# A change to a kernel

A Trainium2 kernel in raw Bass. Each change is traced through the code before it is run; then its result is given, and at the end why.

## The inputs

From the reference program:

~~~python
D_MODEL = 1024
BATCH = 1
SEQ = 1024
DEPTH = 1
CHUNK = 64
Q_BLOCK = 128
D_MIX = D_MODEL
GLA_WIDTH = D_MIX // 2
GLA_HEADS = 4
GLA_DV = GLA_WIDTH // GLA_HEADS
GLA_DK = GLA_DV // 2
GLA_LOWRANK = 16
GLA_TAU = 16.0
DIFF_WIDTH = D_MIX - GLA_WIDTH
DIFF_HEADS = 4
DIFF_DV = DIFF_WIDTH // DIFF_HEADS
DIFF_DQK = DIFF_DV // 2
ROPE_DIM = DIFF_DQK // 4
ROPE_THETA = 500000.0
MEM_LEN = 256
CROSS_HEADS = 4
CROSS_DH = D_MODEL // CROSS_HEADS
EPS = 1e-6
GLA_QK = GLA_HEADS * GLA_DK
DIFF_QK = DIFF_HEADS * 2 * DIFF_DQK
IN_SPLITS = (GLA_QK, GLA_QK, GLA_WIDTH, GLA_WIDTH, GLA_LOWRANK,
             DIFF_QK, DIFF_QK, DIFF_WIDTH, DIFF_WIDTH)
D_IN = 2 * GLA_QK + 2 * GLA_WIDTH + GLA_LOWRANK + 2 * DIFF_QK + 2 * DIFF_WIDTH
kernel_name = "hybrid_gla_diffattn_parallel_heads"
_drawn_inputs = setup_inputs
def setup_inputs(seed: int = 0) -> dict:
    key = jax.random.key(seed)
    ks = jax.random.split(key, 24)
    f32 = jnp.float32
    nrm = lambda k, shape, scale: jax.random.normal(k, shape, f32) * scale
    x = jax.random.normal(ks[0], (BATCH, SEQ, D_MODEL), f32)
    mem = jax.random.normal(ks[1], (BATCH, MEM_LEN, D_MODEL), f32)
    start = jax.random.randint(ks[2], (BATCH, 1), 0, 1024, dtype=jnp.int32)
    positions = (start + jnp.arange(SEQ, dtype=jnp.int32)[None, :]).astype(jnp.int32)
    return {
        "x": x,
        "mem": mem,
        "positions": positions,
        "norm_mix_w": 1.0 + nrm(ks[3], (DEPTH, D_MODEL), 0.02),
        "w_in": nrm(ks[4], (DEPTH, D_MODEL, D_IN), D_MODEL ** -0.5),
        "w_alpha2": nrm(ks[5], (DEPTH, GLA_LOWRANK, GLA_QK), GLA_LOWRANK ** -0.5),
        "b_alpha2": nrm(ks[6], (DEPTH, GLA_QK), 0.1),
        "gla_norm_w": 1.0 + nrm(ks[7], (DEPTH, GLA_DV), 0.02),
        "lam_q1": nrm(ks[8], (DEPTH, DIFF_DQK), 0.1),
        "lam_k1": nrm(ks[9], (DEPTH, DIFF_DQK), 0.1),
        "lam_q2": nrm(ks[10], (DEPTH, DIFF_DQK), 0.1),
        "lam_k2": nrm(ks[11], (DEPTH, DIFF_DQK), 0.1),
        "diff_norm_w": 1.0 + nrm(ks[12], (DEPTH, DIFF_DV), 0.02),
        "w_out": nrm(ks[13], (DEPTH, D_MIX, D_MODEL), D_MIX ** -0.5),
        "norm_cross_w": 1.0 + nrm(ks[14], (DEPTH, D_MODEL), 0.02),
        "norm_mem_w": 1.0 + nrm(ks[15], (DEPTH, D_MODEL), 0.02),
        "w_cq": nrm(ks[16], (DEPTH, D_MODEL, D_MODEL), D_MODEL ** -0.5),
        "w_ckv": nrm(ks[17], (DEPTH, D_MODEL, 2 * D_MODEL), D_MODEL ** -0.5),
        "w_co": nrm(ks[18], (DEPTH, D_MODEL, D_MODEL), D_MODEL ** -0.5),
        "final_norm_w": 1.0 + nrm(ks[19], (D_MODEL,), 0.02),
    }
def setup_inputs(seed=0):
    import zlib
    import numpy as np
    out = dict(_drawn_inputs(seed))
    spreads = {}
    factors = {'norm_mix_w': 3.011,
     'b_alpha2': 3.294,
     'gla_norm_w': 7.163,
     'lam_k1': 8.0,
     'lam_q2': 8.0,
     'diff_norm_w': 8.0,
     'norm_cross_w': 8.0,
     'norm_mem_w': 8.0,
     'final_norm_w': 2.838}
    for name, (base, spread) in spreads.items():
        noise = np.random.default_rng([zlib.crc32(name.encode()), seed]).standard_normal(out[name].shape)
        drawn = base * np.exp(spread * noise) if base else spread * noise
        out[name] = __import__('jax').numpy.asarray(drawn.astype(out[name].dtype))
    for name, factor in factors.items():
        out[name] = (out[name] * factor).astype(out[name].dtype)
    return out
~~~

## The kernel

This version passes the check below. Parts that the changes do not touch are left out, as marked.

~~~python
import math
from contextlib import ExitStack
import numpy as np
from concourse import mybir
F32 = mybir.dt.float32
F32R = mybir.dt.float32r
BF16 = mybir.dt.bfloat16
I32 = mybir.dt.int32
U32 = mybir.dt.uint32
ALU = mybir.AluOpType
ACT = mybir.ActivationFunctionType
AX = mybir.AxisListType
P = 128
S, D, M = 1024, 1024, 256
TT, KT, MT = S // P, D // P, M // P
EPS = 1e-6
CH = 64
GH, GDK, GDV, RANK = 4, 64, 128, 16
DH_N, DQK, DV = 4, 64, 128
XH, XD = 4, 256
ROPE, THETA = 16, 500000.0
LAM_INIT = 0.8 - 0.6 * math.exp(0.0)
NPAIR = GH // 2
NCH = S // CH
GLA_STEPS, DIFF_STEPS = NPAIR * TT, DH_N * TT
NEG = -1e30
C_GQ, C_GK, C_GV, C_GG, C_GA, C_DQ = 0, 256, 512, 1024, 1536, 1552
WC = 512
# ... lines 29 to 35 stand in the diff
    GROUPS += [("cq", 0), ("cq", 1), ("co", 0), ("co", 1)]
def group_stages():
    use = [[("G0", n, c) for n in range(2) for c in range(4)]]
    use += [[("proj", p * TT + t) for t in range(TT)] for p in range(NPAIR)]
    use += [[("proj", GLA_STEPS + h * TT + t) for t in range(TT)] for h in range(DH_N)]
    use += [[("K", 4 * g + c) for c in range(4)] for g in range(2)]
    use += [[("V", g, m) for m in range(MT)] for g in range(2)]
    use += [[("X", g, t) for t in range(TT)] for g in range(2)]
    for half in range(2):
        use += [[("Q", half, 2 * g + c // 2, c % 2) for c in range(4)] for g in range(2)]
# ... lines 46 to 52 stand in the diff
                plan.append(("sq", tiles[n]))
            if 1 <= n <= len(tiles):
# ... lines 55 to 69 stand in the diff
            plan.extend([("qk", s + 1), ("kdT", s + 1)])
# ... lines 71 to 130 stand in the diff
            plan.append(("C", half, 1, t))
            plan.append(("fin", 4 * half + t))
# ... lines 133 to 151 stand in the diff
NTH = {}
for _stage in PLAN:
    SEEN[_stage[0]] = SEEN.get(_stage[0], 0) + 1
    NTH[_stage] = SEEN[_stage[0]]
def at(kind, *which):
    return NTH[(kind, *which)]
def rings(kinds):
    out = {}
    for stage in PLAN:
        if stage[0] in kinds:
            out[stage] = len(out)
    return out
TR = rings({"TQK", "T", "MT", "HT", "PT"})
PJ = rings({"K", "V", "X", "Q", "O", "C"})
# ... lines 166 to 175 left out
def wait(eng, sem, value):
    if value > 0:
        eng.wait_ge(sem, value)
def build(nc, a, out):
    with ExitStack() as ctx:
        def sb(name, shape, dt=F32, stack=ctx):
            return stack.enter_context(nc.sbuf_tensor(name, shape, dt))
        def sem(name):
            return ctx.enter_context(nc.semaphore(name))
        bank0 = ctx.enter_context(nc.psum_tensor("bank0", [P, 512], F32))
        bank1 = ctx.enter_context(nc.psum_tensor("bank1", [P, 512], F32))
        wide = ctx.enter_context(nc.psum_tensor("banks2to5", [P, 4, 512], F32))
        bank6 = ctx.enter_context(nc.psum_tensor("bank6", [P, 512], F32))
        bank7 = ctx.enter_context(nc.psum_tensor("bank7", [P, 512], F32))
        banks = [bank0[:, :], bank1[:, :]] + [wide[:, j, :] for j in range(4)] + [bank6[:, :], bank7[:, :]]
        actT_hi = sb("actT_hi", [P, KT, S], F32R)
        actT_lo = sb("actT_lo", [P, KT, S], F32R)
# ... lines 193 to 195 left out
        ident = sb("ident", [P, P])
# ... lines 197 to 199 left out
        nw_mix = sb("nw_mix", [P, KT])
# ... lines 201 to 214 left out
        rs_x = sb("rs_x", [P, 2 * TT])
# ... lines 216 to 223 left out
        neg_maxs = sb("neg_maxs", [P, 2, 2])
        exp_sum = sb("exp_sum", [P, 2, 2])
        inv_sum = sb("inv_sum", [P, 1])
# ... lines 227 to 232 stand in the diff
        memT_hi = sb("memT_hi", [P, KT, M], F32R, part1)
        memT_lo = sb("memT_lo", [P, KT, M], F32R, part1)
        gate = sb("gate", [P, 512], F32, part1)
# ... lines 236 to 245 left out
        zone_a = ExitStack()
        stage_in = sb("stage_in", [P, NSTAGE, D], F32, zone_a)
        g_u = sb("g_u", [P, NPAIR, 512], F32, zone_a)
# ... lines 249 to 259 stand in the diff
        pos_i = sb("pos_i", [P, TT], I32, zone_a)
        pos_f = sb("pos_f", [P, TT], F32, zone_a)
        ang = sb("ang", [P, TT, ROPE // 2], F32, zone_a)
        ang_k = sb("ang_k", [P, TT, ROPE // 2], I32, zone_a)
# ... lines 264 to 290 left out
        x_res = sb("x_res", [P, TT, D])
# ... lines 292 to 296 left out
        cq_lo = sb("cq_lo", [P, 2, 512], F32R)
        cpT_hi = sb("cpT_hi", [P, MT, 512], F32R)
        cpT_lo = sb("cpT_lo", [P, MT, 512], F32R)
# ... lines 300 to 305 stand in the diff
        d_mixg = [sem(f"gla_mix_stored{j}") for j in range(2)]
        d_mixd = [sem(f"diff_mix_stored{j}") for j in range(4)]
        d_tile = [sem(f"mixed_tile_loaded{j}") for j in range(2)]
        d_xres = [sem(f"residual_loaded{j}") for j in range(TT)]
        d_fw = sem("final_weights_loaded")
        d_out = sem("out_stored")
        pool_c = sem("pool_consts")
        dve_c = sem("dve_consts")
        act_c = sem("act_consts")
        dve_step = sem("dve_step")
        act_step = sem("act_step")
# ... lines 317 to 323 stand in the diff
        g0_pe, g0_dve = sem("gqk_pe"), sem("gqk_done")
        prep_dve = sem("gla_zeros")
        qk_act, qk_dve = sem("gla_qk_hi"), sem("gla_qk_lo")
        kd_pe, kd_act, kd_dve = sem("kendT_pe"), sem("kendT_hi"), sem("kendT_lo")
        pj_pe, pj_act, pj_dve = sem("proj_pe"), sem("proj_act"), sem("proj_dve")
        sc_pe, sc_cp, sc_act, sc_dve = sem("gla_scores_pe"), sem("gla_masked"), sem("gla_scores_hi"), sem("gla_scores_lo")
        kv_pe, st_dve, st_act, stl_dve = sem("gla_kv_pe"), sem("state_ready"), sem("state_hi"), sem("state_lo")
        o_pe, o_act, o_dve, o_pool, of_dve = (sem(n) for n in (
            "gla_out_pe", "gla_out_squares", "gla_out_var", "gla_out_rsqrt", "gla_out_done"))
        ring_pe, ring_act, ring_dve = sem("turned_pe"), sem("turned_hi"), sem("turned_lo")
        s_pe, s_max, s_act, s_dve = sem("scores_pe"), sem("scores_max"), sem("scores_exp"), sem("maps_combined")
# ... lines 335 to 341 stand in the diff
        w_of = {n: a[n][0].rearrange("(k p) n -> k p n", p=P) for n in ("w_out", "w_cq", "w_ckv", "w_co")}
        def weight_tile(n):
            kind, *which = GROUPS[n // KT]
            k = n % KT
# ... lines 346 to 350 left out
            if kind == "diff":
                four = w_in[k, :, C_DQ:C_DQ + 2048].rearrange("p (j c) -> p j c", j=4)
# ... lines 353 to 363 left out
        def cols(t, n=1):
            return slice(t * P, (t + n) * P)
# ... lines 366 to 368 left out
        def ring_job(stage):
# ... lines 370 to 381 left out
            t, kk = w
# ... lines 383 to 385 left out
        def late_job(stage):
# ... lines 387 to 393 left out
            if kind == "Q":
                return cq_hi[:, w[2], :], cq_lo[:, w[2], :], ps, XD ** -0.5
            d = 2 * w[1] + w[2]
            return actT_hi[:, d, 512:1024], actT_lo[:, d, 512:1024], ps, None
# ... lines 398 to 404 stand in the diff
            def load_weight(n):
                if n < len(GROUPS) * KT:
                    src, _ = weight_tile(n)
                    dst = w_raw[:, n % NRAW, :]
                    if len(src.shape) == 3:
# ... lines 410 to 416 stand in the diff
                (nw_head[:, 0:1], a["gla_norm_w"][0].rearrange("(p o) -> p o", o=1)),
# ... lines 418 to 432 stand in the diff
                if kind == "tr" and w[1] == 1 and w[0] + NSTAGE < TT + MT:
                    sp.wait_ge(tr_pe, at("tr", w[0], 1))
                    load_input(w[0] + NSTAGE)
                elif kind == "w":
                    if w[0] + NRAW < len(GROUPS) * KT:
                        sp.wait_ge(w_dve, w[0] + 1)
                        load_weight(w[0] + NRAW)
                elif kind == "ofin":
                    s = w[0]
                    p, t = divmod(s, TT)
                    sp.wait_ge(of_dve, at("ofin", s))
                    sp.dma_start(mixed[cols(t), 256 * p:256 * p + 256],
                                 mix_out[:, 256 * (s % 2):256 * (s % 2) + 256]).then_inc(d_mixg[s % 2], 16)
                elif kind == "pvfin":
                    i = w[0]
                    h, t = divmod(i, TT)
                    sp.wait_ge(pf_dve, at("pvfin", i))
# ... lines 450 to 506 left out
        def _(act):
            steps = [0]
            def then_wait(ins):
                steps[0] += 1
                ins.then_inc(act_step, 1)
                act.wait_ge(act_step, steps[0])
# ... lines 513 to 519 left out
            def copy(dst, src, scale=1.0):
                return act.activation(dst, src, ACT.Copy, scale=scale)
            for stage in PLAN:
                kind, *w = stage
                if kind == "const":
                    act.wait_ge(dve_c, 2)
                    act.activation(sin2[:, :, :, :], ang2[:, :, :, :], ACT.Sin).then_inc(act_c, 1)
                    act.activation(lam_s[:, 2:4], lam_s[:, 0:2], ACT.Exp).then_inc(act_c, 1)
# ... lines 528 to 531 left out
                elif kind == "scale":
                    t = w[0]
                    act.wait_ge(rs_ok, at("sq", t))
                    copy(stage_in[:, t % NSTAGE, :], stage_in[:, t % NSTAGE, :],
                         rs_in[:, t:t + 1]).then_inc(scaled, 1)
                elif kind == "tr":
                    hi, _ = input_dest(*w)
                    act.wait_ge(tr_pe, at(*stage))
                    ps = banks[w[1]].rearrange("p (j c) -> p j c", j=4)
                    copy(hi, ps).then_inc(tr_act, 1)
                elif kind == "w":
                    n = w[0]
# ... lines 544 to 549 stand in the diff
                    _, scale = weight_tile(n)
                    copy(w_hi[:, n % NW, :], w_raw[:, n % NRAW, :],
                         1.0 if scale is None else scale).then_inc(w_act, 1)
                elif kind == "gate":
# ... lines 554 to 561 left out
                    then_wait(act.activation(g_l[:, :, :], g_u[:, :, :], ACT.Abs))
                    then_wait(act.activation(g_l[:, :, :], g_l[:, :, :], ACT.Exp, scale=-1.0))
                    act.activation(g_l[:, :, :], g_l[:, :, :], ACT.Ln, bias=1.0).then_inc(ls_act, 1)
                    c = slice(512 * n, 512 * n + 512)
                    act.wait_ge(gG_dve, n + 1)
                    act.activation(q_dec[:, :, c], g_l[:, :, :], ACT.Exp, scale=1.0 / 16).then_inc(ge_act, 1)
# ... lines 568 to 596 left out
                elif kind == "sc":
# ... lines 598 to 601 left out
                    copy(sc_hi[:, :, :], sc_f[:, :, :]).then_inc(sc_act, 1)
                elif kind == "kv":
                    s = w[0]
                    for n in new_states(s):
# ... lines 606 to 608 left out
                        copy(st_hi[:, n % 4, :], state[:, n % 2, :]).then_inc(st_act, 1)
# ... lines 610 to 614 left out
                elif kind == "proj":
                    s = w[0]
                    i = s - GLA_STEPS
                    act.wait_ge(pj_pe, s + 1)
                    if i >= 2:
# ... lines 620 to 629 stand in the diff
                elif kind in ("TQK", "T", "MT", "HT", "PT"):
                    act.wait_ge(ring_pe, TR[stage] + 1)
                    if stage == ("TQK", 0):
                        act.wait_ge(qk_dve, GLA_STEPS)
                        act.wait_ge(kd_pe, GLA_STEPS)
                    elif kind == "TQK":
                        act.wait_ge(s_pe, w[0])
                    elif stage == ("T", 0, 0):
                        act.wait_ge(of_dve, GLA_STEPS)
                    elif kind == "T":
                        act.wait_ge(pv_pe, w[0])
                    elif kind == "MT":
                        act.wait_ge(pj_pe, GLA_STEPS + DIFF_STEPS)
                    elif kind == "HT":
                        act.wait_ge(pr_pe, PJ[("X", 1, w[0])] + 1 if w[0] < 4 else PJ[("Q", 0, 3, 1)] + 1)
                    elif w[1] or w[0]:
                        prev = ("O", w[0], w[1] - 1, 1) if w[1] else ("O", 0, XH - 1, 1)
                        act.wait_ge(pr_pe, PJ[prev] + 1)
                    hi, _, ps = ring_job(stage)
                    copy(hi, ps).then_inc(ring_act, 1)
                elif kind == "S":
# ... lines 651 to 655 left out
                    for m in range(2):
                        last = act.activation(
                            prob[:, m, 0:n], wide[:, 2 * m:2 * m + 2, :].rearrange("p j c -> p (j c)")[:, 0:n],
                            ACT.Exp, scale=DQK ** -0.5, bias=neg_maxs[:, i % 2, m:m + 1],
                            accum_out=exp_sum[:, i % 2, m:m + 1])
# ... lines 661 to 665 left out
                elif kind in ("Ke", "V", "Q", "O"):
                    job = ("K", w[0]) if kind == "Ke" else stage
                    act.wait_ge(pr_pe, PJ[job] + 1)
                    if stage == ("Ke", 0):
                        act.wait_ge(pf_dve, DIFF_STEPS)
                    if stage == ("O", 0, 0, 0):
                        act.wait_ge(pr_pe, PJ[("X", 1, TT - 1)] + 1)
                    if stage == ("O", 1, 0, 0):
                        act.wait_ge(pr_pe, PJ[("C", 0, 1, 3)] + 1)
# ... lines 675 to 677 left out
                    hi, _, ps, scale = late_job(job)
                    copy(hi, ps, 1.0 if scale is None else scale).then_inc(pr_act, 1)
                elif kind == "nsq":
                    t = w[0]
# ... lines 682 to 708 stand in the diff
                    act.wait_ge(pr_dve, PJ[("C", t // 4, 1, t % 4)] + 1)
                    square(x_res[:, t, :], sq_x[:, TT + t:TT + t + 1], f_act, at("fin", t))
        @block.vector
        def _(dve):
            steps = [0]
            def then_wait(ins):
                steps[0] += 1
                ins.then_inc(dve_step, 1)
                dve.wait_ge(dve_step, steps[0])
            def lo_part(dst, src, hi, scale=None):
                if scale is None:
                    return dve.tensor_tensor(dst, src, hi.bitcast(F32), ALU.subtract)
                return dve.scalar_tensor_tensor(dst, src, scale, hi.bitcast(F32), ALU.mult, ALU.subtract)
            for stage in PLAN:
                kind, *w = stage
                if kind == "const":
# ... lines 725 to 749 left out
                    for op, by in ((ALU.is_gt, math.pi), (ALU.is_lt, -math.pi)):
                        then_wait(dve.tensor_scalar(ang_w[:, :, :, :], ang2[:, :, :, :], by, None, op))
                        then_wait(dve.scalar_tensor_tensor(ang2[:, :, :, :], ang_w[:, :, :, :], -2 * by,
                                                           ang2[:, :, :, :], ALU.mult, ALU.add))
                    dve.tensor_scalar(ang2[:, :, :, :], ang2[:, :, :, :], 3.1415925, -3.1415925,
                                      ALU.min, ALU.max).then_inc(dve_c, 1)
# ... lines 756 to 760 left out
                    dve.tensor_copy(rope_s[:, :, h:ROPE], sin2[:, 1, :, :]).then_inc(dve_c, 1)
                    dve.tensor_scalar(scale_out[:, 0:1], nw_head[:, 0:1], 0.5, None, ALU.mult)
                    dve.tensor_scalar(scale_out[:, 1:2], nw_head[:, 1:2], 0.5 * (1.0 - LAM_INIT), None,
                                      ALU.mult).then_inc(dve_c, 1)
                    dve.wait_ge(act_c, 2)
                    then_wait(dve.scalar_tensor_tensor(neg_lam[:, :], lam_s[:, 3:4], -LAM_INIT, lam_s[:, 2:3],
# ... lines 767 to 774 stand in the diff
                    dve.tensor_scalar(var_in[:, t:t + 1], sq_in[:, t:t + 1], 1.0 / D, EPS,
                                      ALU.mult, ALU.add).then_inc(var_ok, 1)
                elif kind == "tr":
                    hi, lo = input_dest(*w)
                    dve.wait_ge(tr_act, at(*stage))
                    lo_part(lo, banks[w[1]].rearrange("p (j c) -> p j c", j=4), hi).then_inc(tr_dve, 1)
                elif kind == "w":
                    n = w[0]
                    dve.wait_ge(w_act, n + 1)
                    _, scale = weight_tile(n)
                    lo_part(w_lo[:, n % NW, :], w_raw[:, n % NRAW, :], w_hi[:, n % NW, :],
# ... lines 786 to 796 stand in the diff
                    then_wait(dve.scalar_tensor_tensor(g_u[:, :, :], g_u[:, :, :], 0.0, g_l[:, :, :],
                                                       ALU.min, ALU.subtract))
                    for p in range(NPAIR):
# ... lines 800 to 810 left out
                elif kind == "G0e":
# ... lines 812 to 817 left out
                    if c < NPAIR:
                        dve.scalar_tensor_tensor(q_dec[:, c, t], ps, GDK ** -0.5, q_dec[:, c, t],
                                                 ALU.mult, ALU.mult).then_inc(g0_dve, 1)
                    else:
                        p = c - NPAIR
# ... lines 823 to 828 stand in the diff
                    dve.wait_ge(ga_pe, 2)
                    for b in (q_hi, q_lo):
                        dve.memset(b[:, :, 1:3, :].bitcast(F32), 0.0)
                    dve.memset(sc_f[:, :, :], 0.0).then_inc(prep_dve, 1)
                    dve.wait_ge(prep_dve, 1)
                elif kind == "qk":
# ... lines 835 to 839 left out
                    lo_part(k_lo[:, s % 2, :], k_inv[:, p, cols(t)], k_hi[:, s % 2, :]).then_inc(qk_dve, 1)
                elif kind == "kdT":
                    s = w[0]
                    dve.wait_ge(kd_act, s + 1)
                    lo_part(ke_lo[:, s % 2, :], bank1[:, 0:P], ke_hi[:, s % 2, :]).then_inc(kd_dve, 1)
# ... lines 845 to 955 left out
                elif kind in ("Ke", "V", "Q", "O"):
                    job = ("K", w[0]) if kind == "Ke" else stage
                    hi, lo, ps, scale = late_job(job)
                    dve.wait_ge(pr_act, SPLIT[stage] + 1)
                    lo_part(lo, ps, hi, scale).then_inc(pr_dve, 1)
                elif kind in ("X", "C"):
                    g, t = w[-2], w[-1] + (4 * w[0] if kind == "C" else 0)
                    dve.wait_ge(pr_pe, PJ[stage] + 1)
# ... lines 964 to 967 left out
                    dve.tensor_tensor(x_res[:, t, c], ps, x_res[:, t, c], ALU.add).then_inc(pr_dve, 1)
                elif kind == "nsq":
                    t = w[0]
                    dve.wait_ge(n_act, at("nsq", t))
                    dve.tensor_scalar(var_x[:, t:t + 1], sq_x[:, t:t + 1], 1.0 / D, EPS,
                                      ALU.mult, ALU.add).then_inc(n_dve, 1)
# ... lines 974 to 980 stand in the diff
                    pr = tile_a[:, :].rearrange("p (j c) -> p j c", c=M)
                    dve.tensor_tensor(pr, pr, x_inv[:, :].unsqueeze(2).to_broadcast([P, 4, M]),
                                      ALU.mult).then_inc(x_dve, 1)
                elif kind == "fin":
# ... lines 985 to 987 left out
                    dve.tensor_scalar(var_x[:, c], sq_x[:, c], 1.0 / D, EPS, ALU.mult, ALU.add).then_inc(f_dve, 1)
                    dve.wait_ge(d_fw, 16)
                    dve.wait_ge(f_pool, at("fin", t))
                    dve.scalar_tensor_tensor(x_res[:, t, :], x_res[:, t, :], rs_x[:, c], tile_b[:, :],
                                             ALU.mult, ALU.mult).then_inc(fo_dve, 1)
        @block.tensor
        def _(pe):
            def mm3(dst, l_hi, l_lo, r_hi, r_lo, start, stop):
                pe.matmul(dst, l_hi, r_hi, start=start, stop=False)
                pe.matmul(dst, l_hi, r_lo, start=False, stop=False)
                return pe.matmul(dst, l_lo, r_hi, start=False, stop=stop)
            def project(stage, dst, stationary, moving):
                g = GROUP_OF[stage]
                for k in range(KT):
                    n = g * KT + k
                    if stage in FIRST_USE:
                        pe.wait_ge(w_dve, n + 1)
                    slot = n % NW
                    l_hi, l_lo = stationary(k, slot)
                    r_hi, r_lo = moving(k, slot)
                    last = mm3(dst, l_hi, l_lo, r_hi, r_lo, k == 0, k == KT - 1)
                    if stage in LAST_USE:
                        last.then_inc(w_used, 1)
                return last
# ... lines 1012 to 1019 left out
            def activations(c):
                return lambda k, slot: (actT_hi[:, k, c], actT_lo[:, k, c])
            def memory_tokens(c):
                return lambda k, slot: (memT_hi[:, k, c], memT_lo[:, k, c])
            def late_bank(stage):
                wait(pe, pr_dve, PJ[stage] - 3)
                return banks[PJ_BANKS[PJ[stage] % 4]]
            def turn(stage, parts):
                wait(pe, ring_dve, TR[stage] - 1)
                ps = banks[6 + TR[stage] % 2]
                for j, src in enumerate(parts):
                    last = pe.transpose(ps[:, cols(j)], src, ident[:, :])
# ... lines 1032 to 1039 stand in the diff
                    wait(pe, tr_dve, at(*stage) - 2)
                    for j in range(4):
                        last = pe.transpose(banks[kk][:, cols(j)], stage_in[:, t % NSTAGE, cols(4 * kk + j)],
                                            ident[:, :])
                    last.then_inc(tr_pe, 1)
                elif kind == "ga":
                    n = w[0]
# ... lines 1047 to 1067 stand in the diff
                elif kind == "G0":
                    n, c = w
                    g0 = 4 * n + c
                    pe.wait_ge(tr_dve, at("tr", 4 * n + 3, 1))
                    wait(pe, g0_dve, g0 - 3)
                    last = project(stage, banks[4 + g0 % 4], weights(P * c), activations(slice(512 * n, 512 * n + 512)))
                    signal(last, stage, g0_pe)
                elif kind == "kdT":
                    s = w[0]
                    p, t = divmod(s, TT)
                    if s == 0:
                        pe.wait_ge(g0_dve, 8)
                        pe.wait_ge(tr_dve, at("tr", TT + 1, 1))
                    wait(pe, kd_dve, s)
                    pe.transpose(bank1[:, 0:P], k_end[:, p, cols(t)], ident[:, :]).then_inc(kd_pe, 1)
                elif kind == "proj":
                    s = w[0]
                    wait(pe, pj_dve, s)
                    last = project(stage, bank0[:, :], activations(cols(s % TT)),
                                   lambda k, slot: (w_hi[:, slot, :], w_lo[:, slot, :]))
                    signal(last, stage, pj_pe)
                elif kind == "sc":
                    s = w[0]
                    pe.wait_ge(qk_dve, s + 1)
                    wait(pe, sc_cp, s)
# ... lines 1093 to 1175 left out
                elif kind == "PV":
                    i = w[0]
                    t = i % TT
                    pe.wait_ge(ring_dve, TR[("T", i, t // 4)] + 1)
                    wait(pe, pf_dve, i)
                    if i == 0:
                        pe.wait_ge(kd_dve, GLA_STEPS)
                    for b in range(t + 1):
                        v = (i - t + b) % NV
                        last = mm3(bank1[:, 0:P], prT_hi[:, b, :], prT_lo[:, b, :],
                                   dv_hi[:, v, :], dv_lo[:, v, :], b == 0, b == t)
                    last.then_inc(pv_pe, 1)
                elif kind == "K":
# ... lines 1189 to 1194 stand in the diff
                    last = project(stage, ps[:, 0:M], weights(P * (w[0] % 4)), memory_tokens(slice(0, M)))
                    signal(last, stage, pr_pe)
                elif kind == "V":
                    last = project(stage, late_bank(stage), memory_tokens(cols(w[1])),
                                   lambda k, slot: (w_hi[:, slot, :], w_lo[:, slot, :]))
                    signal(last, stage, pr_pe)
                elif kind == "MT":
                    t, kk = w
                    pe.wait_ge(d_tile[t % 2], 16 * (t // 2 + 1))
                    turn(stage, [(tile_a, tile_b)[t % 2][:, cols(4 * kk + j)] for j in range(4)])
                elif kind == "X":
                    g, t = w
                    if g == 0:
                        pe.wait_ge(ring_dve, TR[("MT", t, 1)] + 1)
                    last = project(stage, late_bank(stage), activations(cols(t)),
                                   lambda k, slot: (w_hi[:, slot, :], w_lo[:, slot, :]))
# ... lines 1211 to 1218 stand in the diff
                    last = project(stage, late_bank(stage), weights(P * (2 * (h % 2) + d)),
                                   activations(slice(0, 512)))
                    signal(last, stage, pr_pe)
                elif kind == "SC":
                    half, h = w
                    pe.wait_ge(pr_dve, PJ[("Q", half, h, 1)] + 1)
                    wait(pe, x_act, at(*stage) - 1)
# ... lines 1226 to 1231 left out
                elif kind == "PT":
                    half, h, m = w
                    pe.wait_ge(x_dve, at("soft", half, h))
                    turn(stage, [tile_a[:, M * t + P * m:M * t + P * m + P] for t in range(4)])
                elif kind == "O":
                    half, h, d = w
                    pe.wait_ge(ring_dve, TR[("PT", half, h, 1)] + 1)
                    ps = late_bank(stage)
                    c = slice(XD * h + P * d, XD * h + P * d + P)
                    for m in range(MT):
                        last = mm3(ps, cv_hi[:, m, c], cv_lo[:, m, c], cpT_hi[:, m, :], cpT_lo[:, m, :],
                                   m == 0, m == MT - 1)
# ... lines 1244 to 1251 stand in the diff
         "lam_q2", "lam_k2", "diff_norm_w", "w_out", "norm_cross_w", "norm_mem_w", "w_cq", "w_ckv", "w_co",
         "final_norm_w"]
def kernel(**inputs):
# ... lines 1255 to 1267 left out
~~~

## The check

Each version is built for the chip and then run in the instruction-level simulator with its race detector on. The run must end, and the outputs must be finite and agree with the reference within bounds. A version can fail by a data race, a semaphore race, a deadlock, NaN or inf, wrong values, a read of memory that it has not written, or a refusal by the build. The simulator fills memory that was never written with NaN and refuses most reads of bytes that still belong to an earlier tile.

## Change 1, to the kernel above

~~~diff
--- before.py
+++ after.py
@@ -29,7 +29,7 @@
 NW = 13
 NRAW = 4
 NSTAGE = 4
-NV = 10
+NV = 11
 GROUPS = [("gqk",)] + [("gla", p) for p in range(NPAIR)] + [("diff", h) for h in range(DH_N)]
 GROUPS += [("ck", 0), ("ck", 1), ("cv", 0), ("cv", 1), ("out", 0), ("out", 1)]
 for _half in range(2):
@@ -46,7 +46,7 @@
         use += [[("C", half, g, t) for t in range(TT // 2)] for g in range(2)]
     return use
 def stages():
-    plan = [("const",)]
+    plan = []
     def load(tiles):
         for n in range(len(tiles) + 2):
             if n < len(tiles):
@@ -55,15 +55,19 @@
                 plan.append(("scale", tiles[n - 1]))
             if n >= 2:
                 plan.extend(("tr", tiles[n - 2], kk) for kk in range(2))
-    for n in range(2):
-        load(list(range(4 * n, 4 * n + 4)))
-        plan.extend([("ga", n), ("G0", n, 0), ("gaT", n), ("G0", n, 1), ("z", n), ("gate", n)])
-        plan.extend([("G0", n, 2), ("G0", n, 3)])
-        if n == 1:
-            load([TT, TT + 1])
-        plan.extend(("G0e", n, c) for c in range(4))
+                if tiles[n - 2] == 0:
+                    plan.append(("const",))
+    load([0, 1, 2, 3])
+    plan.extend([("ga", 0), ("G0", 0, 0), ("z", 0), ("G0", 0, 1), ("gate", 0)])
+    load([4, 5, 6, 7])
+    plan.extend([("G0", 0, 2), ("G0", 0, 3)])
+    plan.extend(("G0e", 0, c) for c in range(4))
+    plan.extend([("ga", 1), ("G0", 1, 0), ("z", 1), ("G0", 1, 1), ("gate", 1)])
+    load([TT, TT + 1])
+    plan.extend([("G0", 1, 2), ("G0", 1, 3)])
+    plan.extend(("G0e", 1, c) for c in range(4))
     plan.append(("glaprep",))
-    plan.extend([("qk", 0), ("kdT", 0), ("proj", 0)])
+    plan.extend([("proj", 0), ("qk", 0), ("kdT", 0)])
     for s in range(GLA_STEPS):
         plan.extend([("sc", s), ("kv", s)])
         if s + 1 < GLA_STEPS:
@@ -71,60 +75,53 @@
         if s:
             plan.append(("ofin", s - 1))
         plan.extend([("proj", s + 1), ("o", s)])
-    plan.extend([("ofin", GLA_STEPS - 1), ("proj", GLA_STEPS + 1), ("TQK", 0)])
+    plan.extend([("proj", GLA_STEPS + 1), ("ofin", GLA_STEPS - 1), ("TQK", 0)])
     for i in range(DIFF_STEPS):
         plan.append(("S", i))
-        if i:
-            plan.append(("PV", i - 1))
+        if i >= 2:
+            plan.append(("pvfin", i - 2))
         if i + 1 < DIFF_STEPS:
             plan.append(("TQK", i + 1))
         plan.append(("comb", i))
-        if i:
-            plan.append(("pvfin", i - 1))
         if i + 2 < DIFF_STEPS:
             plan.append(("proj", GLA_STEPS + i + 2))
         if i == DIFF_STEPS - 1:
-            break
+            plan.append(("K", 0))
+        if i:
+            plan.append(("PV", i - 1))
         plan.extend(("T", i, g) for g in range(i % TT // 4 + 1))
     last = DIFF_STEPS - 1
-    plan.extend([("K", 0), ("K", 1), ("T", last, 0), ("T", last, 1), ("K", 2)])
-    plan.extend([("PV", last), ("pvfin", last), ("K", 3), ("Ke", 0), ("Ke", 1), ("Ke", 2), ("Ke", 3)])
-    for c in range(4, 8):
-        plan.extend([("K", c), ("Ke", c)])
-    plan.extend([("loadm", 0), ("loadm", 1)])
-    for g in range(2):
-        for m in range(MT):
-            plan.append(("V", g, m))
-    plan.extend(("loadx", t) for t in range(TT))
+    plan.extend([("pvfin", last - 1), ("K", 1), ("K", 2), ("PV", last), ("Ke", 0), ("pvfin", last)])
+    plan.extend([("loadm", 0), ("loadm", 1), ("K", 3), ("Ke", 1), ("Ke", 2), ("Ke", 3)])
+    fill = [[("K", c), ("Ke", c)] for c in range(4, 8)] + [[("V", g, m)] for g in range(2) for m in range(MT)]
     for t in range(TT):
+        plan.extend(fill[t])
         plan.extend(("MT", t, kk) for kk in range(2))
         if t + 2 < TT:
             plan.append(("loadm", t + 2))
+    plan.extend(("loadx", t) for t in range(TT))
     plan.append(("loadw",))
-    def norm_half(half, between=None):
-        for t in range(4):
-            plan.append(("nsq", 4 * half + t))
-            plan.append(("nscale", 4 * half + t))
-            if between:
-                between(t)
-            plan.extend(("HT", 4 * half + t, kk) for kk in range(2))
     for t in range(TT):
         plan.append(("X", 0, t))
-    for t in range(4):
-        plan.append(("X", 1, t))
-    norm_half(0, lambda t: plan.append(("X", 1, 4 + t)))
+    for t in range(TT):
+        plan.extend([("X", 1, t), ("nsq", t)])
+        if 1 <= t <= 4:
+            plan.extend(("HT", t - 1, kk) for kk in range(2))
     for half in range(2):
-        plan.extend([("Q", half, 0, 0), ("Q", half, 0, 1)])
-        for h in range(XH):
-            plan.append(("SC", half, h))
+        plan.extend([("Q", half, 0, 0), ("Q", half, 0, 1), ("SC", half, 0), ("Q", half, 1, 0),
+                     ("soft", half, 0), ("Q", half, 1, 1)])
+        turned = [("HT", t, kk) for t in range(4, TT) for kk in range(2)] if half == 0 else []
+        for h in range(1, XH):
+            plan.extend([("SC", half, h), ("PT", half, h - 1, 0), ("PT", half, h - 1, 1)])
             if h + 1 < XH:
-                plan.append(("Q", half, h + 1, 0))
-            plan.append(("soft", half, h))
-            if h + 1 < XH:
-                plan.append(("Q", half, h + 1, 1))
-            plan.extend([("PT", half, h, 0), ("PT", half, h, 1), ("O", half, h, 0), ("O", half, h, 1)])
-        if half == 0:
-            norm_half(1)
+                plan.extend([("Q", half, h + 1, 0), ("soft", half, h)])
+                plan.extend([("O", half, h - 1, 0), ("O", half, h - 1, 1), ("Q", half, h + 1, 1)])
+            else:
+                plan.extend(turned[:4])
+                plan.append(("soft", half, h))
+                plan.extend([("O", half, h - 1, 0), ("O", half, h - 1, 1)])
+                plan.extend(turned[4:])
+        plan.extend([("PT", half, XH - 1, 0), ("PT", half, XH - 1, 1), ("O", half, XH - 1, 0), ("O", half, XH - 1, 1)])
         for t in range(4):
             plan.append(("C", half, 0, t))
         for t in range(4):
@@ -133,19 +130,34 @@
     return plan
 def with_weights(plan):
     use = group_stages()
+    place = {stage: n for n, stage in enumerate(plan)}
+    def behind(stage):
+        n = place[stage]
+        if stage[0] == "proj":
+            ends = ("o",) if stage[1] <= GLA_STEPS else ("T",)
+            while n + 1 < len(plan) and not (plan[n][0] in ends and plan[n + 1][0] not in ends):
+                n += 1
+        elif stage[0] == "Q" and stage[2] % 2 == stage[3] == 1:
+            while plan[n][0] != "PT":
+                n += 1
+            n += 1
+        return plan[n]
     after = {}
     for g in range(1, len(use)):
         before = use[g - 1]
+        early = NW - KT
         for k in range(KT):
-            early = k < NW - KT
-            where = before[min(2 * k + 1, len(before) - 1)] if early else before[-1]
-            after.setdefault(where, []).append(("w", g * KT + k))
+            where = before[(k + 1) * len(before) // (early + 1)] if k < early and len(before) > 4 else (
+                before[min(k // 2, len(before) - 2)] if k < early else before[-1])
+            after.setdefault(behind(where), []).append(("w", g * KT + k))
     for k in range(KT):
         after.setdefault(("tr", k // 2, 1), []).append(("w", k))
     out = []
     for stage in plan:
         out.append(stage)
-        out.extend(after.get(stage, []))
+        out.extend(sorted(after.get(stage, [])))
+    order = [stage[1] for stage in out if stage[0] == "w"]
+    assert order == sorted(order)
     return out
 PLAN = with_weights(stages())
 SEEN = {}
@@ -227,6 +239,7 @@
         map_ratio = sb("map_ratio", [P, 1])
         eps_sum = sb("eps_sum", [P, 2])
         x_negmax = sb("x_negmax", [P, 4])
+        x_negmaxs = sb("x_negmaxs", [P, 4])
         x_sum = sb("x_sum", [P, 4])
         x_inv = sb("x_inv", [P, 4])
         part1 = ExitStack()
@@ -249,11 +262,9 @@
         g_l = sb("g_l", [P, NPAIR, 512], F32, zone_a)
         g_keep = sb("g_keep", [P, 512], F32, zone_a)
         ga_raw = sb("ga_raw", [P, KT, RANK], F32, zone_a)
-        ga_hi = sb("ga_hi", [P, KT, RANK], F32R, zone_a)
-        ga_lo = sb("ga_lo", [P, KT, RANK], F32R, zone_a)
-        ga_tok = sb("ga_tok", [P, 4, RANK], F32, zone_a)
-        gaT = sb("gaT", [RANK, 512], F32, zone_a)
-        wa2 = sb("wa2", [RANK, GH * GDK], F32, zone_a)
+        ga_both = sb("ga_both", [P, KT, P], F32R, zone_a)
+        gaT = sb("gaT", [2 * RANK, 512], F32, zone_a)
+        wa2 = sb("wa2", [2 * RANK, GH * GDK], F32, zone_a)
         lam_in = sb("lam_in", [P, 4, DQK], F32, zone_a)
         lam_pr = sb("lam_pr", [P, 2, DQK], F32, zone_a)
         lam_s = sb("lam_s", [P, 4], F32, zone_a)
@@ -300,6 +311,7 @@
         tile_a = sb("tile_a", [P, D])
         tile_b = sb("tile_b", [P, D])
         mixed = nc.dram_tensor("mixed", (S, D), F32, kind="Internal").ap()
+        d_norm = sem("norm_weights_loaded")
         d_const = sem("consts_loaded")
         d_stage = [sem(f"input_tile_loaded{j}") for j in range(NSTAGE)]
         d_raw = [sem(f"weight_loaded{j}") for j in range(NRAW)]
@@ -317,7 +329,7 @@
         sq_sum, var_ok, rs_ok, scaled = sem("in_squares"), sem("in_var"), sem("in_rsqrt"), sem("in_scaled")
         tr_pe, tr_act, tr_dve = sem("inT_pe"), sem("inT_hi"), sem("inT_lo")
         w_act, w_dve, w_used = sem("w_hi_ready"), sem("w_lo_ready"), sem("w_used")
-        ga_pe, ga_dve, gaT_pe, gaT_dve = sem("ga_pe"), sem("ga_copied"), sem("gaT_pe"), sem("gaT_copied")
+        ga_pe, ga_dve = sem("gaT_pe"), sem("gaT_copied")
         z_pe, z_act, ls_act, gG_dve, gD_dve, ge_act, ge_dve = (sem(n) for n in (
             "gate_logits_pe", "gate_logits_read", "log_term_ready", "gate_cumsum", "gate_to_end",
             "gate_exps", "gate_decay"))
@@ -335,7 +347,7 @@
         pv_pe, pv_act, pv_dve, pv_pool, pf_dve = (sem(n) for n in (
             "pv_pe", "pv_squares", "pv_var", "pv_rsqrt", "pv_done"))
         pr_pe, pr_act, pr_dve = sem("late_proj_pe"), sem("late_proj_hi"), sem("late_proj_done")
-        n_act, n_dve, n_pool, ns_act = sem("res_squares"), sem("res_var"), sem("res_rsqrt"), sem("res_scaled")
+        n_act, n_dve, n_pool = sem("res_squares"), sem("res_var"), sem("res_rsqrt")
         x_pe, x_max, x_act, x_dve = sem("cross_pe"), sem("cross_max"), sem("cross_exp"), sem("cross_probs")
         f_act, f_dve, f_pool, fo_dve = sem("fin_squares"), sem("fin_var"), sem("fin_rsqrt"), sem("fin_out")
         w_in = a["w_in"][0].rearrange("(k p) n -> k p n", p=P)
@@ -398,7 +410,6 @@
         block = ctx.enter_context(nc.Block())
         @block.sync
         def _(sp):
-            sp.dma_start(nw_mix[:, :], a["norm_mix_w"][0].rearrange("(k p) -> p k", p=P)).then_inc(d_const, 16)
             def load_input(t):
                 src = a["x"][0, cols(t), :] if t < TT else a["mem"][0, cols(t - TT), :]
                 sp.dma_start(stage_in[:, t % NSTAGE, :], src).then_inc(d_stage[t % NSTAGE], 16)
@@ -410,7 +421,11 @@
                         dst = dst.rearrange("p (j c) -> p j c", j=src.shape[1])
                     sp.dma_start(dst, src).then_inc(d_raw[n % NRAW], 16)
             load_input(0)
+            sp.dma_start(nw_mix[:, :], a["norm_mix_w"][0].rearrange("(k p) -> p k", p=P)).then_inc(d_norm, 16)
             load_input(1)
+            load_weight(0)
+            load_weight(1)
+            load_input(2)
             for dst, src in (
                 (nw_cross[:, :], a["norm_cross_w"][0].rearrange("(k p) -> p k", p=P)),
                 (nw_mem[:, :], a["norm_mem_w"][0].rearrange("(k p) -> p k", p=P)),
@@ -418,15 +433,15 @@
                 (nw_head[:, 1:2], a["diff_norm_w"][0].rearrange("(p o) -> p o", o=1)),
                 (b_gate[:, :], a["b_alpha2"][0].rearrange("(k p) -> p k", p=P)),
                 (ga_raw[:, :, :], a["w_in"][0, :, C_GA:C_DQ].rearrange("(k p) r -> p k r", p=P)),
-                (wa2[:, :], a["w_alpha2"][0]),
+                (wa2[0:RANK, :], a["w_alpha2"][0]),
+                (wa2[RANK:2 * RANK, :], a["w_alpha2"][0]),
                 (pos_i[:, :], a["positions"][0].rearrange("(t p) -> p t", p=P)),
             ):
                 sp.dma_start(dst, src).then_inc(d_const, 16)
             for j, name in enumerate(("lam_q1", "lam_k1", "lam_q2", "lam_k2")):
                 sp.dma_start(lam_in[:, j, :], a[name].partition_broadcast(P)[:, 0, :]).then_inc(d_const, 16)
-            load_input(2)
             load_input(3)
-            for n in range(NRAW):
+            for n in range(2, NRAW):
                 load_weight(n)
             for stage in PLAN:
                 kind, *w = stage
@@ -544,6 +559,8 @@
                     act.wait_ge(d_raw[n % NRAW], 16 * (n // NRAW + 1))
                     wait(act, w_used, n - NW + 1)
                     if n == 0:
+                        act.wait_ge(d_norm, 16)
+                    if n == 7 * KT:
                         act.wait_ge(d_const, 16 * 13)
                     if n == 7 * KT + 2 * 2 * KT:
                         act.wait_ge(dve_c, 4)
@@ -620,10 +637,7 @@
                         act.wait_ge(ring_pe, TR[("TQK", i - 2)] + 1)
                     copy(qk_tok[:, i % 2, :, ROPE:DQK],
                          bank0[:, 0:256].rearrange("p (j c) -> p j c", j=4)[:, :, ROPE:DQK])
-                    if i >= NV:
-                        act.wait_ge(pv_pe, i - NV + 1)
-                    if i >= 3:
-                        act.wait_ge(pv_pe, i - 2)
+                    wait(act, pv_pe, i - NV + TT)
                     copy(dv_hi[:, i % NV, :], bank0[:, 256:384])
                     act.wait_ge(pj_dve, s)
                     act.activation(tanh_g[:, 0:P], bank0[:, 384:512], ACT.Tanh, scale=0.5).then_inc(pj_act, 1)
@@ -682,27 +696,19 @@
                     g = ("X", 1, t)
                     act.wait_ge(pr_dve, PJ[g] + 1)
                     square(x_res[:, t, :], sq_x[:, t:t + 1], n_act, at("nsq", t))
-                elif kind == "nscale":
-                    t = w[0]
-                    act.wait_ge(n_pool, at("nsq", t))
-                    if t == 0:
-                        act.wait_ge(ring_pe, TR[("MT", TT - 1, 1)] + 1)
-                    elif t == 4:
-                        act.wait_ge(ring_pe, TR[("PT", 0, XH - 1, 1)] + 1)
-                    else:
-                        act.wait_ge(ring_pe, TR[("HT", t - 1, 1)] + 1)
-                    copy(tile_a[:, :], x_res[:, t, :], rs_x[:, t:t + 1]).then_inc(ns_act, 1)
                 elif kind == "soft":
                     u = at("soft", *w)
                     act.wait_ge(x_max, u)
-                    if w[1]:
-                        act.wait_ge(ring_pe, TR[("PT", w[0], w[1] - 1, 1)] + 1)
+                    if u > 1:
+                        act.wait_ge(ring_pe, TR[("PT", *divmod(u - 2, XH), 1)] + 1)
                     else:
-                        act.wait_ge(ring_pe, TR[("HT", 4 * w[0] + 3, 1)] + 1)
+                        act.wait_ge(ring_pe, TR[("MT", TT - 2, 1)] + 1)
                     for j in range(4):
+                        t = 4 * w[0] + j
                         last = act.activation(
                             tile_a[:, M * j:M * j + M], wide[:, 2 + j // 2, M * (j % 2):M * (j % 2) + M],
-                            ACT.Exp, bias=x_negmax[:, j:j + 1], accum_out=x_sum[:, j:j + 1])
+                            ACT.Exp, scale=rs_x[:, t:t + 1], bias=x_negmaxs[:, j:j + 1],
+                            accum_out=x_sum[:, j:j + 1])
                     last.then_inc(x_act, 1)
                 elif kind == "fin":
                     t = w[0]
@@ -767,8 +773,10 @@
                                                        ALU.add, ALU.subtract))
                     then_wait(dve.tensor_tensor(ga_raw[:, :, :], ga_raw[:, :, :],
                                                 nw_mix[:, :].unsqueeze(2).to_broadcast([P, KT, RANK]), ALU.mult))
-                    then_wait(dve.tensor_copy(ga_hi[:, :, :], ga_raw[:, :, :]))
-                    lo_part(ga_lo[:, :, :], ga_raw[:, :, :], ga_hi[:, :, :]).then_inc(dve_c, 1)
+                    ga_hi, ga_lo = ga_both[:, :, 0:RANK], ga_both[:, :, RANK:2 * RANK]
+                    dve.memset(ga_both[:, :, 2 * RANK:P].bitcast(F32), 0.0)
+                    then_wait(dve.tensor_copy(ga_hi, ga_raw[:, :, :]))
+                    lo_part(ga_lo, ga_raw[:, :, :], ga_hi).then_inc(dve_c, 1)
                 elif kind == "sq":
                     t = w[0]
                     dve.wait_ge(sq_sum, at("sq", t))
@@ -786,11 +794,7 @@
                             scale).then_inc(w_dve, 1)
                 elif kind == "ga":
                     dve.wait_ge(ga_pe, at(*stage))
-                    dve.tensor_copy(ga_tok[:, :, :], banks[2][:, 0:4 * RANK].rearrange(
-                        "p (j c) -> p j c", j=4)).then_inc(ga_dve, 1)
-                elif kind == "gaT":
-                    dve.wait_ge(gaT_pe, at(*stage))
-                    dve.tensor_copy(gaT[:, :], banks[3][0:RANK, :]).then_inc(gaT_dve, 1)
+                    dve.tensor_copy(gaT[:, :], banks[3][0:2 * RANK, :]).then_inc(ga_dve, 1)
                 elif kind == "gate":
                     n = w[0]
                     dve.wait_ge(ls_act, n + 1)
@@ -823,6 +827,7 @@
                         dve.tensor_tensor(k_inv[:, p, t], ps, k_inv[:, p, t], ALU.mult)
                         dve.tensor_tensor(k_end[:, p, t], ps, k_end[:, p, t], ALU.mult).then_inc(g0_dve, 1)
                 elif kind == "glaprep":
+                    dve.wait_ge(pool_c, 6)
                     dve.wait_ge(tr_pe, at("tr", TT + 1, 1))
                     dve.wait_ge(tr_act, at("tr", TT + 1, 1))
                     dve.wait_ge(z_pe, 2)
@@ -974,7 +979,10 @@
                 elif kind == "SC":
                     dve.wait_ge(x_pe, at(*stage))
                     four = wide[:, 2:4, :].rearrange("p j (i c) -> p (j i) c", c=M)
-                    dve.tensor_reduce(x_negmax[:, :], four, AX.X, ALU.max, negate=True).then_inc(x_max, 1)
+                    then_wait(dve.tensor_reduce(x_negmax[:, :], four, AX.X, ALU.max, negate=True))
+                    rs = rs_x[:, 4 * w[0]:4 * w[0] + 4]
+                    dve.wait_ge(n_pool, at("nsq", 4 * w[0] + 3))
+                    dve.tensor_tensor(x_negmaxs[:, :], x_negmax[:, :], rs, ALU.mult).then_inc(x_max, 1)
                 elif kind == "soft":
                     dve.wait_ge(x_act, at(*stage))
                     then_wait(dve.reciprocal(x_inv[:, :], x_sum[:, :]))
@@ -1032,8 +1040,8 @@
                 last.then_inc(ring_pe, 1)
             for stage in PLAN:
                 kind, *w = stage
-                if kind == "const":
-                    pe.wait_ge(pool_c, 6)
+                if kind == "sq" and w[0] == 0:
+                    pe.wait_ge(pool_c, 4)
                 elif kind == "tr":
                     t, kk = w
                     pe.wait_ge(scaled, at("scale", t))
@@ -1047,21 +1055,14 @@
                     pe.wait_ge(dve_c, 5)
                     pe.wait_ge(tr_dve, at("tr", 4 * n + 3, 1))
                     wait(pe, z_act, n)
-                    for t in range(4 * n, 4 * n + 4):
-                        for k in range(KT):
-                            last = mm3(banks[2][:, RANK * (t % 4):RANK * (t % 4) + RANK],
-                                       actT_hi[:, k, cols(t)], actT_lo[:, k, cols(t)],
-                                       ga_hi[:, k, :], ga_lo[:, k, :], k == 0, k == KT - 1)
+                    c = slice(512 * n, 512 * n + 512)
+                    for k in range(KT):
+                        pe.matmul(banks[3], ga_both[:, k, :], actT_hi[:, k, c], start=k == 0, stop=False)
+                        last = pe.matmul(banks[3], ga_both[:, k, :], actT_lo[:, k, c], start=False, stop=k == KT - 1)
                     last.then_inc(ga_pe, 1)
-                elif kind == "gaT":
+                elif kind == "z":
                     n = w[0]
                     pe.wait_ge(ga_dve, n + 1)
-                    for j in range(4):
-                        last = pe.transpose(banks[3][0:RANK, cols(j)], ga_tok[:, j, :], ident[:, :])
-                    last.then_inc(gaT_pe, 1)
-                elif kind == "z":
-                    n = w[0]
-                    pe.wait_ge(gaT_dve, n + 1)
                     for p in range(NPAIR):
                         last = pe.matmul(banks[2 + p], wa2[:, cols(p)], gaT[:, :], start=True, stop=True)
                     last.then_inc(z_pe, 1)
@@ -1189,6 +1190,7 @@
                     ps = late_bank(stage)
                     if w[0] == 0:
                         pe.wait_ge(s_act, DIFF_STEPS)
+                    if w[0] == 2:
                         pe.wait_ge(pj_dve, GLA_STEPS + DIFF_STEPS)
                     if w[0] == 3:
                         pe.wait_ge(pf_dve, DIFF_STEPS)
@@ -1211,8 +1213,8 @@
                     signal(last, stage, pr_pe)
                 elif kind == "HT":
                     t, kk = w
-                    pe.wait_ge(ns_act, at("nscale", t))
-                    turn(stage, [tile_a[:, cols(4 * kk + j)] for j in range(4)])
+                    pe.wait_ge(pr_dve, PJ[("X", 1, t)] + 1)
+                    turn(stage, [x_res[:, t, cols(4 * kk + j)] for j in range(4)])
                 elif kind == "Q":
                     half, h, d = w
                     pe.wait_ge(ring_dve, TR[("HT", 4 * half + 3, 1)] + 1)
@@ -1244,8 +1246,12 @@
                     last.then_inc(pr_pe, 1)
                 elif kind == "C":
                     half, g, t = w
-                    pe.wait_ge(pr_dve, PJ[("O", half, XH - 1, 1)] + 1)
-                    last = project(stage, late_bank(stage), activations(slice(512 + P * t, 640 + P * t)),
+                    pe.wait_ge(pr_dve, PJ[("O", half, XH - 2, 1)] + 1)
+                    def outputs(k, slot):
+                        if k == KT - 2:
+                            pe.wait_ge(pr_dve, PJ[("O", half, XH - 1, 1)] + 1)
+                        return actT_hi[:, k, 512 + P * t:640 + P * t], actT_lo[:, k, 512 + P * t:640 + P * t]
+                    last = project(stage, late_bank(stage), outputs,
                                    lambda k, slot: (w_hi[:, slot, :], w_lo[:, slot, :]))
                     signal(last, stage, pr_pe)
 NAMES = ["x", "mem", "positions", "norm_mix_w", "w_in", "w_alpha2", "b_alpha2", "gla_norm_w", "lam_q1", "lam_k1",
~~~

### Trace

**1. The diff, hunk by hunk.**
- `NV` goes from 10 to 11.
- `stages()`: `const` moves behind `tr` of tile 0, and the `ga`/`z`/`gate`/`G0` order changes. `pvfin`, `PV` and `K` move in the diff-attention loop and its tail. `Ke`, `V` and `MT` interleave, `nscale` goes, `PT`/`O` run one head late, and `HT` of tiles 4 to 7 moves inside half 0.
- `with_weights`: new places for the weight stages, plus an assert on their order.
- New `x_negmaxs`. `ga_both` replaces `ga_hi`/`ga_lo`/`ga_tok`. `gaT` and `wa2` get 32 rows.
- Semaphores: `d_norm` is added; `gaT_pe`, `gaT_dve` and `ns_act` go.
- SP: a new DMA order, with `wa2` loaded twice.
- ACT: `w` waits on `d_norm`, and the 13-count moves to n = 56. `dv_hi` has a new wait, and `soft` a new scale, bias and wait.
- DVE: `ga_both` is built, `ga` copies `gaT`, `glaprep` waits `pool_c` 6, and `SC` writes `x_negmaxs`.
- PE: the `pool_c` wait moves, `ga` becomes two matmuls per k, `K` splits its waits, `HT` reads `x_res`, and `C` gets a late wait.

**2. Does the constant count still reach 13?** `d_const` now gets nine list entries (nw_cross, nw_mem, two nw_head, b_gate, ga_raw, two wa2, pos_i) plus four lam rows, which makes 13. `nw_mix` is counted on `d_norm`. DVE multiplies `ga_raw` by `nw_mix` in `const` with no printed `d_norm` wait of its own. However, `("w", 0)` sits behind `("tr", 0, 1)` and ahead of `const`; ACT waits `d_norm` at n == 0, and DVE waits `w_act` 1 there. The DMA therefore precedes the read.

**3. The low-rank gate.** The stationary operand `ga_both[:, k, :]` is 128 by 128: columns 0–15 hi, 16–31 lo, 32–127 zeroed by the memset. The moving operand is 512 columns, so the output is exactly one 2 KiB bank, `banks[3]`. Rows 0–15 receive hi·act and rows 16–31 lo·act, each over hi and lo of act. `gaT` copies 32 rows, and `wa2`, holding the matrix twice, sums the halves in the contraction. Bank 3 is next written by `z` for p = 1, which waits `ga_dve` n+1. `ga` 1 waits `z_act` 1. The values agree.

**4. Can `NV = 11` overwrite a live value tile?** The wait is `pv_pe >= i - 11 + 8 = i - 3`, so PV 0..i-4 are done. Slot i % 11 last held tile i-11, whose head ends at tile i-4 at the latest. For i = 11, tile 0 belongs to head 0, which ends at PV 7, and the wait is 8. Can the wait block? The projection for i stands in iteration i-2, when the PE plan has already issued PV up to i-4. For i = 31 that is PV 27, count 28, and the wait is 28. This is satisfied.

**5. The loop's `pvfin`/`PV` order.** In iteration i the order is S(i), pvfin(i-2), TQK(i+1), comb(i), proj, PV(i-1), T(i). PE's PV(i-1) does `wait(pe, pf_dve, i-1)`, which needs pvfin 0..i-2. pvfin(i-2) is already earlier in the plan: for i = 2, PV(1) waits 1, from pvfin(0). No cycle here.

**6. The tail.** At i = 31 the order is S(31), pvfin(29), comb(31), K(0), PV(30), T(31,0), T(31,1). Then comes `("pvfin", last - 1), ("K", 1), ("K", 2), ("PV", last), ("Ke", 0), ("pvfin", last)`. Previously the order was `("PV", last), ("pvfin", last), ("K", 3), ("Ke", 0)`. So `Ke` 0 has crossed in front of `pvfin` 31. Which waits belong to `Ke` 0?
 - ACT, unchanged: `if stage == ("Ke", 0): act.wait_ge(pf_dve, DIFF_STEPS)`, that is 32, and only afterwards `copy(...).then_inc(pr_act, 1)`.
 - DVE, unchanged: `dve.wait_ge(pr_act, SPLIT[stage] + 1)`. For the first split stage this is the first `pr_act` increment.

**7. Who brings `pf_dve` to 32?** DVE's handler for `pvfin` is left out. The printed readers fix the count: SP does `sp.wait_ge(pf_dve, at("pvfin", i))`, so the value is one per `pvfin` stage, and the semaphore is "pv_done" in the `_dve` naming. The 32nd increment belongs to `pvfin` 31.
 DVE issues its stream in `PLAN` order, so at `Ke` 0 it has finished 31 of them (pvfin 0..30) and `pf_dve` is 31. DVE then blocks on `pr_act` >= 1. ACT is blocked on `pf_dve` >= 32 ahead of the copy that would raise `pr_act`. DVE cannot reach `pvfin` 31. That is a cycle of two engines, independent of timing.

**8. Is there an escape?** No earlier stage raises `pr_act`: `Ke`, `V`, `Q` and `O` raise it in the printed code, and `Ke` 0 is the first of them. The one opening is an unseen DVE handler raising `pf_dve` already under `PV`. The SP wait by `at("pvfin", i)` and the separate `pvfin` stage speak against that. PE would also stop: K(3) waits `pf_dve` 32.

**9. The K banks.** K(0) no longer waits `pj_dve`. It waits `s_act` 32, which follows DVE's maximum for S(31), itself after the last `proj` stage in DVE's order. The drop is covered whichever bank `PJ_BANKS`, left out, assigns.

**10. Cross attention without `nscale`.** `HT` transposes raw `x_res` after `pr_dve` of X(1,t). The row factor returns as `scale=rs_x[:, t:t + 1]` with bias −max·rs. rs is positive, so the exponent is the same. DVE waits `n_pool` before `x_max`, which covers ACT's read of `rs_x`. `x_negmaxs` is rewritten only after DVE passes `soft`'s `x_act`. `tile_a`: for u = 1 ACT waits MT 6, its last even tile, and later ones wait the previous `PT`. `HT` 4–7 wait `pr_pe` of Q(0,3,1) before overwriting `actT`.

**11. `C`.** The first wait covers heads 0–2 (k 0..5). At k == 6 `outputs` waits head 3's `O`. This is closed by that line.

**12. Space.** `dv_hi`/`dv_lo` and `ga_both` grow by a few KiB per partition; the total cannot be formed from the printed lines.

**13. Weighing.** The deciding item is the `Ke` 0 / `pvfin` 31 cycle: ACT needs the 32nd `pf_dve`, and DVE must first pass a wait on ACT. It is met on every schedule. No earlier race or value fault was found. The forecast is a hang at the start of the cross-key split, with a DVE handler that raises `pf_dve` elsewhere as the remaining doubt.

Verdict before the run: it deadlocks (chance of passing: 12 in 100).

### Result

The version failed with a data race.

~~~text
PsumBankConflict: PSUM bank conflict (core 0): PE WRITE(bank0) and the earlier Activation READ(bank0) both use PSUM bank 0, partitions 0-31, and nothing orders them: the earlier instruction is Activation instruction #69 and engine PE is only synchronized with Activation instructions through #68.
Prior Instruction I-863 : ACT Activation wait:S[inT_pe]>=19 out=[dt.float32r@memT_hi_set+128:[[2048, 128], [256, 4], [1, 128]]] in=[dt.float32@bank0_set:[[512, 128], [1, 512]], 0, 1, 0] func=ActivationFunctionType.Copy  update:S[inT_hi]++1
Current Instruction I-5497 :  PE Matmult wait:S[w_lo_ready]>=9 out=[dt.float32@bank0_set:[[512, 128], [1, 512]]] in=[dt.float32r@w_hi_set+4096:[[6656, 128], [1, 512]], dt.float32r@actT_hi_set:[[8192, 128], [1, 128]]] start_tensor_calc=True stop_tensor_calc=False tile_size=(128, 128) tile_position=(0, 0) 
~~~

## Trying a fix

The current instruction is PE's first matmul of `proj` 0: it writes bank0 and waits `w_lo_ready` 9, the count of weight n = 8. The prior one is ACT's copy of `("tr", 9, 0)`: its `inT_pe` 19 follows 16 turns of tiles 0-7 and two of tile 8. PE is synchronized only through ACT #68; this copy is #69. `kdT` 0 holds the `tr_dve` wait for the last turn, 20, and used to precede `proj` 0. The line `plan.extend([("proj", 0), ("qk", 0), ("kdT", 0)])` moved the writer ahead of it. A repair must order `proj` 0 after both readers, ACT and DVE; waiting in `proj` keeps the new order. The same kind of slip puts `Ke` 0 before `pvfin` 31, whose `pf_dve` it likely needs (step 7).

~~~diff
--- before.py
+++ after.py
@@ -92,5 +92,5 @@
         plan.extend(("T", i, g) for g in range(i % TT // 4 + 1))
     last = DIFF_STEPS - 1
-    plan.extend([("pvfin", last - 1), ("K", 1), ("K", 2), ("PV", last), ("Ke", 0), ("pvfin", last)])
+    plan.extend([("pvfin", last - 1), ("K", 1), ("K", 2), ("PV", last), ("pvfin", last), ("Ke", 0)])
     plan.extend([("loadm", 0), ("loadm", 1), ("K", 3), ("Ke", 1), ("Ke", 2), ("Ke", 3)])
     fill = [[("K", c), ("Ke", c)] for c in range(4, 8)] + [[("V", g, m)] for g in range(2) for m in range(MT)]
@@ -1084,4 +1084,6 @@
                 elif kind == "proj":
                     s = w[0]
+                    if s == 0:
+                        pe.wait_ge(tr_dve, at("tr", TT + 1, 1))
                     wait(pe, pj_dve, s)
                     last = project(stage, bank0[:, :], activations(cols(s % TT)),
~~~

DVE raises `tr_dve` to 20 only after ACT's copies, so `proj` 0 writes a bank that both have read. Those turns stand earlier in every engine's plan and need nothing from `proj` 0, so the wait cannot block. `pvfin` 31 needs no `Ke`, so the swap removes the likely cycle, and the bank counts keep their order. No space is added. The remaining risk is a hidden fault at a left-out buffer or wait, since many stages moved. Chance of passing: 69 in 100.

The patched version passed the check.

The run confirms that the wait for count 20 in `proj` 0 closes the race; the patched version was not run on a chip. The wait cures the fault; bank 0 alone needed 19, and the wait in `kdT` 0 is now redundant. The swap gives up `Ke` 0 ahead of `pvfin` 31. It rests on a left-out `pvfin` handler, and no run tested either hunk alone, so the cycle is not proven.

## Why change 1 failed

The deciding rule is in the message and in the Trainium skill's PSUM page. A TensorE write and a ScalarE read overlapping in one bank and quadrant raise `PSUM_COLLISION`, and the read mostly returns wrong data, so a chip that overlaps them is harmed (not run). Before the change, `kdT` 0 stood ahead of `proj` 0 in PE's queue, and its first-trip wait protected bank 0 as well as bank 1.

The trace in hindsight. No step visited `plan.extend([("proj", 0), ("qk", 0), ("kdT", 0)])`. Step 1 lists the new `ga`/`z`/`gate`/`G0` order but omits this swap, and step 13 then says that no earlier race was found. That assumed that the waits guarding bank 0 still ran first. Listing the waits inside each overtaken stage would have shown the one under `s == 0` in `kdT`.

The cycle of steps 6 and 7 follows from the printed waits if, as is likely, the left-out DVE handler raises `pf_dve` at `pvfin`. The run stopped earlier, so that hang was never seen. The patched version does not have it, since it puts `("pvfin", last)` ahead of `("Ke", 0)`. As a ranking, step 13 was wrong, because the bank conflict comes near the start of the kernel.

To carry over. When a plan edit moves one stage ahead of another on the same engine, list the waits inside the stage that was overtaken, first-trip waits included, and check which of them guarded memory that the moved stage reads or writes, here a PSUM bank.
